# Moving the last kept residual to the scalar engine, splitting one expert-weight reload further, and reordering the final normalisation

A Trainium2 kernel in raw Bass, reviewed for correctness before it was run.

## The reference

~~~python
import math
import jax, jax.numpy as jnp
from jax import lax
import numpy as np
D_MODEL = 1024
BATCH = 1
SEQ = 256
DEPTH = 1
CHUNK = 64
CONV_WIDTH = 1024
CONV_K = 3
SSM_WIDTH = 512
SSM_GROUP = 16
SSM_GROUPS = SSM_WIDTH // SSM_GROUP
SSM_STATE = 64
DT_MIN = 1e-3
DT_MAX = 1e-1
N_BRANCHES = 2
IN_COLS = 3 * CONV_WIDTH + SSM_WIDTH + N_BRANCHES * D_MODEL
N_EXPERT_GROUPS = 4
EXPERTS_PER_GROUP = 8
N_EXPERTS = N_EXPERT_GROUPS * EXPERTS_PER_GROUP
EXPERT_FF = 512
TOP_K_INNER = 2
EPS = 1e-6
kernel_name = "hybrid_conv_s5_hiermoe_block"
def rms_norm(x, g):
    xf = x.astype(jnp.float32)
    y = xf * lax.rsqrt(jnp.mean(xf * xf, axis=-1, keepdims=True) + EPS)
    return (y * g.astype(jnp.float32)).astype(x.dtype)
def short_conv_branch(xc, bg, cg, conv_w, conv_b, w_out):
    v = cg * xc
    y = lax.conv_general_dilated(
        v, conv_w.astype(v.dtype), window_strides=(1,), padding=[(CONV_K - 1, 0)],
        dimension_numbers=("NWC", "WIO", "NWC"), feature_group_count=CONV_WIDTH)
    y = y + conv_b
    return (bg * y) @ w_out
def _ssm_combine(e1, e2):
    a1, s1 = e1
    a2, s2 = e2
    return a1 * a2, a2 * s1 + s2
def s5_branch(u, a_re, a_im, log_dt, b_re, b_im, c_re, c_im, d_skip, w_glu_a, w_glu_b):
    bsz, length, _ = u.shape
    f32 = jnp.float32
    uf = u.astype(f32).reshape(bsz, length, SSM_GROUPS, SSM_GROUP)
    lam = lax.complex(a_re.astype(f32), a_im.astype(f32))
    dt = jnp.exp(log_dt.astype(f32))[:, None]
    a_bar = jnp.exp(lam * dt)
    b = lax.complex(b_re.astype(f32), b_im.astype(f32))
    b_bar = ((a_bar - 1.0) / lam)[..., None] * b
    bu = lax.complex(jnp.einsum("gnh,blgh->blgn", b_bar.real, uf),
                     jnp.einsum("gnh,blgh->blgn", b_bar.imag, uf))
    a_seq = jnp.broadcast_to(a_bar[None, None], bu.shape)
    _, states = lax.associative_scan(_ssm_combine, (a_seq, bu), axis=1)
    y = (jnp.einsum("ghn,blgn->blgh", c_re.astype(f32), states.real)
         - jnp.einsum("ghn,blgn->blgh", c_im.astype(f32), states.imag))
    y = y.reshape(bsz, length, SSM_WIDTH) + d_skip.astype(f32) * u.astype(f32)
    y = jax.nn.gelu(y).astype(u.dtype)
    return (y @ w_glu_a) * jax.nn.sigmoid(y @ w_glu_b)
def hier_moe(h, w_route_group, b_route_group, w_route_expert, b_route_expert,
             w_gate, w_up, w_down):
    bsz, length, d = h.shape
    t = bsz * length
    hf = h.reshape(t, d)
    f32 = jnp.float32
    pg = jax.nn.softmax((hf @ w_route_group + b_route_group).astype(f32), axis=-1)
    pg_top, g_idx = lax.top_k(pg, 1)
    le = (hf @ w_route_expert + b_route_expert).astype(f32).reshape(t, N_EXPERT_GROUPS, EXPERTS_PER_GROUP)
    le_sel = jnp.take_along_axis(le, g_idx[:, :, None], axis=1)[:, 0]
    pe = jax.nn.softmax(le_sel, axis=-1)
    pe_top, e_idx = lax.top_k(pe, TOP_K_INNER)
    pe_top = pe_top / jnp.sum(pe_top, axis=-1, keepdims=True)
    weights = pg_top * pe_top
    expert_ids = g_idx * EXPERTS_PER_GROUP + e_idx
    combine = jnp.sum(jax.nn.one_hot(expert_ids, N_EXPERTS, dtype=f32) * weights[..., None], axis=1)
    out = jnp.zeros((t, d), f32)
    for e in range(N_EXPERTS):
        a = jax.nn.silu(hf @ w_gate[e]) * (hf @ w_up[e])
        out = out + combine[:, e:e + 1] * (a @ w_down[e]).astype(f32)
    return out.astype(h.dtype).reshape(bsz, length, d)
def setup_inputs(seed: int = 0) -> dict:
    key = jax.random.key(seed)
    ks = jax.random.split(key, 24)
    f32 = jnp.float32
    nrm = lambda k, shape, scale: jax.random.normal(k, shape, f32) * scale
    L_, D = DEPTH, D_MODEL
    G, N, H = SSM_GROUPS, SSM_STATE, SSM_GROUP
    return {
        "x": nrm(ks[0], (BATCH, SEQ, D), 1.0),
        "norm_mix": 1.0 + nrm(ks[1], (L_, D), 0.01),
        "w_in": nrm(ks[2], (L_, D, IN_COLS), D ** -0.5),
        "conv_w": nrm(ks[3], (L_, CONV_K, 1, CONV_WIDTH), CONV_K ** -0.5),
        "conv_b": nrm(ks[4], (L_, CONV_WIDTH), 0.01),
        "w_conv_out": nrm(ks[5], (L_, CONV_WIDTH, D), CONV_WIDTH ** -0.5),
        "ssm_a_re": -0.5 + nrm(ks[6], (L_, G, N), 0.01),
        "ssm_a_im": jnp.pi * jnp.arange(N, dtype=f32)[None, None, :] + nrm(ks[7], (L_, G, N), 0.01),
        "ssm_log_dt": jax.random.uniform(ks[8], (L_, G), f32, math.log(DT_MIN), math.log(DT_MAX)),
        "ssm_b_re": nrm(ks[9], (L_, G, N, H), (2 * H) ** -0.5),
        "ssm_b_im": nrm(ks[10], (L_, G, N, H), (2 * H) ** -0.5),
        "ssm_c_re": nrm(ks[11], (L_, G, H, N), (2 * N) ** -0.5),
        "ssm_c_im": nrm(ks[12], (L_, G, H, N), (2 * N) ** -0.5),
        "ssm_d": nrm(ks[13], (L_, SSM_WIDTH), 1.0),
        "w_glu_a": nrm(ks[14], (L_, SSM_WIDTH, D), SSM_WIDTH ** -0.5),
        "w_glu_b": nrm(ks[15], (L_, SSM_WIDTH, D), SSM_WIDTH ** -0.5),
        "gate_bias": nrm(ks[16], (L_, N_BRANCHES, D), 0.01),
        "w_o": nrm(ks[17], (L_, D, D), D ** -0.5),
        "norm_ffn": 1.0 + nrm(ks[18], (L_, D), 0.01),
        "w_route_group": nrm(ks[19], (L_, D, N_EXPERT_GROUPS), D ** -0.5),
        "b_route_group": nrm(ks[20], (L_, N_EXPERT_GROUPS), 0.01),
        "w_route_expert": nrm(ks[21], (L_, D, N_EXPERTS), D ** -0.5),
        "b_route_expert": nrm(ks[22], (L_, N_EXPERTS), 0.01),
        "w_gate": nrm(jax.random.fold_in(ks[23], 0), (L_, N_EXPERTS, D, EXPERT_FF), D ** -0.5),
        "w_up": nrm(jax.random.fold_in(ks[23], 1), (L_, N_EXPERTS, D, EXPERT_FF), D ** -0.5),
        "w_down": nrm(jax.random.fold_in(ks[23], 2), (L_, N_EXPERTS, EXPERT_FF, D), EXPERT_FF ** -0.5),
        "norm_final": 1.0 + nrm(jax.random.fold_in(ks[23], 3), (D,), 0.01),
    }
def reference(x, norm_mix, w_in, conv_w, conv_b, w_conv_out, ssm_a_re, ssm_a_im, ssm_log_dt,
              ssm_b_re, ssm_b_im, ssm_c_re, ssm_c_im, ssm_d, w_glu_a, w_glu_b, gate_bias, w_o,
              norm_ffn, w_route_group, b_route_group, w_route_expert, b_route_expert,
              w_gate, w_up, w_down, norm_final):
    bsz, length, d = x.shape
    c0, c1, c2, c3 = CONV_WIDTH, 2 * CONV_WIDTH, 3 * CONV_WIDTH, 3 * CONV_WIDTH + SSM_WIDTH
    for l in range(DEPTH):
        h = rms_norm(x, norm_mix[l])
        p = h @ w_in[l]
        xc, bg, cg, u, gl = p[..., :c0], p[..., c0:c1], p[..., c1:c2], p[..., c2:c3], p[..., c3:]
        gates = jax.nn.sigmoid(gl.reshape(bsz, length, N_BRANCHES, d) + gate_bias[l])
        ya = short_conv_branch(xc, bg, cg, conv_w[l], conv_b[l], w_conv_out[l])
        yb = s5_branch(u, ssm_a_re[l], ssm_a_im[l], ssm_log_dt[l], ssm_b_re[l], ssm_b_im[l],
                       ssm_c_re[l], ssm_c_im[l], ssm_d[l], w_glu_a[l], w_glu_b[l])
        mixed = gates[..., 0, :] * ya + gates[..., 1, :] * yb
        x = x + mixed @ w_o[l]
        h2 = rms_norm(x, norm_ffn[l])
        x = x + hier_moe(h2, w_route_group[l], b_route_group[l], w_route_expert[l],
                         b_route_expert[l], w_gate[l], w_up[l], w_down[l])
    return rms_norm(x, norm_final)
_drawn_inputs = setup_inputs
def setup_inputs(seed=0):
    import zlib
    import numpy as np
    out = dict(_drawn_inputs(seed))
    spreads = {}
    factors = {'conv_b': 3.541,
     'ssm_a_re': 64.0,
     'ssm_log_dt': 16.452,
     'ssm_b_re': 25.32,
     'ssm_b_im': 17.075,
     'ssm_c_im': 12.059,
     'gate_bias': 8.0,
     'norm_ffn': 2.712,
     'b_route_group': 3.612,
     'b_route_expert': 8.0,
     'norm_final': 34.49,
     'ssm_a_im': 4.196,
     'ssm_c_re': 8.0}
    for name, (base, spread) in spreads.items():
        noise = np.random.default_rng([zlib.crc32(name.encode()), seed]).standard_normal(out[name].shape)
        drawn = base * np.exp(spread * noise) if base else spread * noise
        out[name] = __import__('jax').numpy.asarray(drawn.astype(out[name].dtype))
    for name, factor in factors.items():
        out[name] = (out[name] * factor).astype(out[name].dtype)
    return out
~~~

## The kernel before

This version passed the check below.

Parts that the change does not touch are left out, as marked.

~~~python
from contextlib import ExitStack
import concourse.bass as bass
from concourse import mybir
D = 1024
T = 256
P = 128
KD = D // P
TB = T // P
SSM = 512
YB = SSM // P
GROUPS, STATE, GH = 32, 64, 16
ST = GROUPS * STATE // P
NEG, EG, NE = 4, 8, 32
FF = 512
KF = FF // P
EPS = 1e-6
UNIT = 4096
RING = 8
MIX_RING = 7
NEIGHBOURS = (RING, RING + 1, 3, 4, 5, 6, RING + 3, 0, 1, 2, MIX_RING, RING + 2)
MIX_UNITS = 17
U_PIECES = 4
U_LANDS = ((0, 1), (1, 1), (2, 1), (3, 1), (4, 2), (6, 2))
X_LANDS = ((0, 1), (1, 1), (2, 2), (4, 2), (6, 2))
MEAN_AFTER = 4
U_BANKS = (4, 5, 6, 7)
SLOTS = 32
PACK = P // SLOTS
PACKS = NE // PACK
PACK_UNITS = 12
ROUNDS = T // SLOTS
OVER_AT = 2
HEAD = 5
HEAD_PIECES = 6
LAST_COLUMNS = ((2, 0, 512), (3, 512, 256), (1, 768, 256))
LAST_DOWN = ((0, 0, 2), (0, 2, KF), (1, 0, KF), (2, 0, KF - 1), (2, KF - 1, KF))
# ... lines 37 to 43 left out
UNITS = expert_units_in_order()
TRANSFERS = [(v, 1) for v in range(PACK_UNITS + 4)]
# ... lines 46 to 48 left out
UNSELECTED = 1.0e4
TWO_PI = 6.283185307179586
PI_HI, PI_MID = 6.28125, 0.0019350051879882812
PI_LO = TWO_PI - PI_HI - PI_MID
ROUNDER = 12582912.0
PI_CLAMP = 3.1415925
EULER = 2.718281828459045
MASKED = -1.0e30
R_GMIX, R_ARE, R_AIM, R_LOGDT, R_CONVW, R_CONVB, R_GATEB, R_SSMD, R_GFFN, N_COLS = \
    0, 8, 24, 40, 56, 80, 88, 104, 108, 116
N_LOGITS = NEG + NE
STATES_KEPT = 6
GATE_LAG = 2
# ... lines 62 to 84 left out
def block_kernel(nc, x_in, x_columns, columns, mix, s5_b, s5_c, norm_ffn, route_w, route_b, first, middle, last_slices, last_left, last_third, last_most, last_least,
# ... lines 86 to 89 left out
    ALU = mybir.AluOpType
    ACT = mybir.ActivationFunctionType
    AX = mybir.AxisListType
    SCHEDULE = mixer_schedule()
    ctx = ExitStack()
    with ctx:
        def sb(name, shape, dt=f32):
            return ctx.enter_context(nc.sbuf_tensor(name, shape, dt))
        def sem(name):
            return ctx.enter_context(nc.semaphore(name))
# ... lines 100 to 124 left out
        most = sb("most", [P, 1], i32)
        def region(name, n, flat=None):
            if flat is None:
                flat = sb(name, [P, n])
            def view(at, *shape):
                size = 1
                for d in shape:
# ... lines 132 to 196 left out
        BT = s5_region(0, YB, 2, P)
        CT = s5_region(1024, 2, YB, P)
        sprod = s5_region(2048, 2, 2, T)
        lowT = s5_region(3072, 2, ST, 16)
        highT = s5_region(3584, 2, ST, 16)
        extra1 = s5_region(0, UNIT)
        rot_region = region("rot_region", UNIT, slot_memory(RING + 0))
        rot = rot_region(0, 2, 2, 4, T)
        extra0 = rot_region(0, UNIT)
        bank = [ctx.enter_context(nc.psum_tensor(f"bank{i}", [P, 512], f32)) for i in range(8)]
        loaded = [sem(f"loaded{i}") for i in range(RING)]
        extra_in = [sem(f"extra_in{i}") for i in range(4)]
        units_used = sem("units_used")
        expert_units = sem("expert_units")
        x_in_s = [sem(f"x_in{i}") for i in range(TB)]
        cols_in = sem("cols_in")
        b_in = sem("b_in")
        c_in = sem("c_in")
        route_in = sem("route_in")
        ffn_in = sem("ffn_in")
        head_in = sem("head_in")
        left_half = sem("left_half")
        right_half = sem("right_half")
        gate_half = sem("gate_half")
        fin_in = sem("fin_in")
        unit_row_ready = sem("unit_row_ready")
        fin_psum = sem("fin_psum")
        fin_ready = sem("fin_ready")
        consts = sem("consts")
        pool_step = sem("pool_step")
        act_step = sem("act_step")
        dve_step = sem("dve_step")
        sumsq = sem("sumsq")
        meansq = sem("meansq")
        rstd = sem("rstd")
        x_cols_in = [sem(f"x_cols_in{k}") for k, _ in X_LANDS]
        u_in = [sem(f"u_in{k}") for k, _ in U_LANDS]
        h_raw_ready = sem("h_raw_ready")
        square_step = sem("square_step")
        square_psum = sem("square_psum")
# ... lines 237 to 263 left out
        gb_psum = sem("gb_psum")
        gb_ready = sem("gb_ready")
        glu_psum = sem("glu_psum")
        glu_sig = sem("glu_sig")
        mixed_ready = sem("mixed_ready")
        wo_psum = sem("wo_psum")
        x2_ready = sem("x2_ready")
        xg_pool = sem("xg_pool")
        h2_ready = sem("h2_ready")
        wr_ready = sem("wr_ready")
        hot_ready = sem("hot_ready")
        x2T_psum = sem("x2T_psum")
        x2T_act = sem("x2T_act")
        x2_kept = sem("x2_kept")
        logits_psum = sem("logits_psum")
        residual_psum = sem("residual_psum")
        group_sum = sem("group_sum")
        weight_ready = sem("weight_ready")
        expin_ready = sem("expin_ready")
        exp_ready = sem("exp_ready")
        member_ready = sem("member_ready")
        rank_psum = sem("rank_psum")
        most_ready = sem("most_ready")
        rank_ready = sem("rank_ready")
        first_sel = sem("first_sel")
        sel_ready = [sem("sel_ready"), sem("over_sel_ready")]
        wsel_ready = [sem("wsel_ready"), sem("over_wsel_ready")]
        gather_psum = [sem("gather_psum"), sem("over_gather_psum")]
        wselT_psum = [sem("wselT_psum"), sem("over_wselT_psum")]
        wselT_ready = [sem("wselT_ready"), sem("over_wselT_ready")]
        xT_act = [sem("xT_act"), sem("over_xT_act")]
# ... lines 295 to 308 left out
        over_slots = sem("over_slots")
        over_done = sem("over_done")
        moe_psum = sem("moe_psum")
        fg_ready = sem("fg_ready")
        left_ready = sem("left_ready")
        out_act = sem("out_act")
        out_dve = sem("out_dve")
        stored = sem("stored")
        SLOT_ORDER = [RING, RING + 1] + [u % MIX_RING for u in range(MIX_UNITS - MIX_RING, MIX_UNITS - 2)] + \
                     [RING + 3, MIX_RING] + [u % MIX_RING for u in range(MIX_UNITS - 2, MIX_UNITS)] + [RING + 2]
        slots = [(slot_memory(i), loaded[i]) for i in range(RING)]
        slots += list(zip((extra0, extra1, extra2, extra3), extra_in))
        assert sorted(NEIGHBOURS) == sorted(SLOT_ORDER)
        LEFT, RIGHT, TOKENS = (len(SLOT_ORDER) - i for i in (3, 2, 1))
        HALF = UNIT // 2
        FURTHER = {LEFT: 1, RIGHT: 2, TOKENS: 3, PACK_UNITS: 1, PACK_UNITS + 1: 1}
        def slot_of(v):
            return SLOT_ORDER[v] if v < len(SLOT_ORDER) else NEIGHBOURS[v % len(NEIGHBOURS)]
        def transfer_of(v):
            return next((first, n) for first, n in TRANSFERS if first <= v < first + n)
        def units_before(pk, what=None):
            return sum(p < pk or (p == pk and what is not None and w in what) for p, w, _ in UNITS)
        def mix_slot(u):
            return slot_memory(u % MIX_RING)
        def transfers_to(slot, units):
            return sum(u % MIX_RING == slot for u in units if u != U_U)
        def last_mix_unit(slot):
            return max(u for u in range(MIX_UNITS) if u % MIX_RING == slot)
        def mix_loaded(eng, u):
            eng.wait_ge(loaded[u % MIX_RING], 16 * transfers_to(u % MIX_RING, range(u + 1)))
        def w8(u):
            return mix_slot(u).rearrange("p (k n) -> p k n", k=KD)
        U_U, U_PARTS, U_CO, U_GLU, U_WO = 0, {"x": 1, "b": 2, "c": 3, "ga": 4, "gb": 5}, 11, (13, 14), (15, 16)
        def glu_half(u):
            return mix_slot(u).rearrange("p (i k n) -> p i k n", i=2, k=4)
        PIECES = ((0, 0, 512, 4), (0, 512, 512, 5), (1, 0, 512, 6), (1, 512, 384, 7), (1, 896, 128, 0))
        TURNED_BANKS, LOGIT_BANKS, RANK_BANKS = (0, 1, 2, 3, 2), (3, 1), (3, 1)
        KEPT = 3
        LAST = len(PIECES) - 1
# ... lines 348 to 354 left out
        ACT_BANK, Y_BANK, CO_BANKS = 0, 3, (0, 2, 1)
# ... lines 356 to 369 left out
        GATHER_PARTS, GATHER_BANKS = ((0,), (1, 2, 3), (4, 5, 6, 7)), (0, 2, 3)
# ... lines 371 to 379 left out
        def _(sp):
# ... lines 381 to 419 left out
            def load_expert_units(v, n):
# ... lines 421 to 429 left out
                sp.dma_start(all_slots[:, place:place + n, :].rearrange("p i n -> p (i n)"),
                             rows[:, UNIT * (at % 4):UNIT * (at % 4 + n)]).then_inc(slots[taken[0]][1], 16)
            def load_expert_unit(v):
                dst, landed = slots[slot_of(v)]
# ... lines 434 to 441 left out
                elif slot_of(v) < RING:
                    sp.wait_ge(units_used, last_mix_unit(slot_of(v)) + 1)
                sp.dma_start(dst[:, 0:src.shape[1]], src).then_inc(landed, 16)
            def load_left():
                dst, landed = slots[slot_of(LEFT)]
                src = expert_source(*UNITS[LEFT])
                sp.wait_ge(left_half, 1)
                sp.dma_start(dst[:, 0:HALF], src[:, 0:HALF]).then_inc(landed, 16)
                load_head(3, 0, head_fourth[0])
                sp.wait_ge(wo_psum, KEPT)
                sp.dma_start(dst[:, HALF:UNIT], src[:, HALF:UNIT]).then_inc(landed, 16)
            def load_right():
                dst, landed = slots[slot_of(RIGHT)]
                src, at = expert_source(*UNITS[RIGHT]), PIECES[LAST - 1][2] * KD // 2
                sp.wait_ge(xg_pool, KEPT)
                load_head(0, 0, head[:, 0, :])
                sp.wait_ge(right_half, 1)
                sp.dma_start(dst[:, 0:at], src[:, 0:at]).then_inc(landed, 16)
                load_second_tokens()
                sp.wait_ge(wo_psum, LAST)
                sp.dma_start(dst[:, HALF:HALF + at], src[:, HALF:HALF + at]).then_inc(landed, 16)
                sp.wait_ge(wo_psum, LAST + 1)
                sp.dma_start(dst.rearrange("p (h n) -> p h n", h=2)[:, :, at:HALF],
                             src.rearrange("p (h n) -> p h n", h=2)[:, :, at:HALF]).then_inc(landed, 16)
                load_head(3, FF // 2, head_fourth[1])
            def load_tokens_part(c0, c1):
                dst, landed = slots[slot_of(TOKENS)]
                sp.dma_start(dst[:, c0:c1], expert_source(*UNITS[TOKENS])[:, c0:c1]).then_inc(landed, 16)
            def pieces_kept(n):
                sp.wait_ge(sumsq, n)
                sp.wait_ge(xg_pool, n)
                sp.wait_ge(x2T_psum, n)
                sp.wait_ge(x2_kept, n)
            def load_first_tokens():
                sp.wait_ge(gb_psum, KD)
                load_tokens_part(TB * D + 4 * P, UNIT)
                pieces_kept(2)
                load_tokens_part(0, D)
            def load_second_tokens():
                pieces_kept(KEPT)
                load_tokens_part(D, D + 512)
            def load_last_tokens():
                sp.wait_ge(logits_psum, TB)
                load_head(4, 0, head_fifth)
                sp.wait_ge(residual_psum, 1)
                load_tokens_part(D + 512, TB * D + 4 * P)
            def load_head(r, c0, place):
                sp.dma_start(place, second_gate[:, FF * r + c0:FF * r + c0 + place.shape[1]]).then_inc(head_in, 16)
            def load_halves(v):
                dst, landed = slots[slot_of(v)]
                first_unit = v - PACK_UNITS
                at = (HEAD + KD * first_unit) * FF
                sp.wait_ge(gate_half, first_unit + 1)
                sp.dma_start(dst[:, HALF:UNIT], second_gate[:, at:at + HALF]).then_inc(landed, 16)
                sp.wait_ge(expert_units, first_unit + 1)
                sp.dma_start(dst[:, 0:HALF], second_gate[:, at + HALF:at + UNIT]).then_inc(landed, 16)
            def load_shifted(v):
                dst, landed = slots[slot_of(v)]
                first_unit = v - PACK_UNITS
                at = (HEAD + KD * first_unit) * FF
                n = min(UNIT, PACK * UNIT - at)
                sp.wait_ge(expert_units, first_unit + 1)
                sp.dma_start(dst[:, 0:n], second_gate[:, at:at + n]).then_inc(landed, 16)
            def over_load():
                with sp.Fori(1, ROUNDS) as rnd:
                    with sp.If(most_r > rnd * SLOTS):
                        with sp.Fori(0, PACKS) as it:
                            base = ((rnd - 1) * PACKS + it + 1) * PACK_UNITS
                            sp.wait_ge(over_units, base)
                            for w in range(PACK_UNITS):
                                e = w % PACK
                                view, landed = ((gate_v, over_gate), (up_v, over_up), (down_v, over_down))[w // PACK]
                                if w == 2 * PACK:
                                    sp.wait_ge(over_units, base + PACK)
                                sp.dma_start(slots[w % (2 * PACK)][0].rearrange("p (e n) -> p e n", e=1),
                                             view[:, bass.ds(it * PACK + e, 1), :]).then_inc(landed, 16)
            sp.wait_ge(s_ready, ST)
            sp.wait_ge(q_used, ST)
# ... lines 520 to 547 left out
            for b in range(TB):
                sp.wait_ge(out_dve, b + 1)
                sp.wait_ge(out_act, b + 1)
                sp.dma_start(out[0, b * P:(b + 1) * P, :], o_sb[:, b, :]).then_inc(stored, 16)
            sp.wait_ge(stored, 16 * TB)
        @block.gpsimd
        def _(pool):
# ... lines 555 to 583 left out
            nc.gpsimd.iota(slot_low[:], pattern=[[1, SLOTS]], base=-int(UNSELECTED), channel_multiplier=0,
                           allow_small_or_imprecise_dtypes=True).then_inc(slots_moved, 1)
            def output_matrices():
                k_re, k_im, minus_re, minus_im = (s5c[:, i, :].unsqueeze(2).to_broadcast([P, ST, 2 * GH]) for i in (14, 15, 12, 13))
# ... lines 588 to 614 left out
            nc.gpsimd.tensor_tensor(wr[:], wr[:], cols[:, R_GFFN:R_GFFN + KD].unsqueeze(2).to_broadcast([P, KD, N_LOGITS]),
                                    ALU.mult).then_inc(wr_ready, 1)
            def times_gain(i):
                pool.wait_ge(x2_ready, i + 1)
                nc.gpsimd.tensor_tensor(*scaled_piece(i), ALU.mult).then_inc(xg_pool, 1)
            def norm_factor(b):
                pool.wait_ge(meansq, 1 + b)
                nc.gpsimd.tensor_tensor(stat[:, 4 + b:5 + b], stat[:, 2 + b:3 + b], halfneg[:, 0:1], ALU.pow).then_inc(rstd, 1)
            pool.wait_ge(ffn_in, 16)
            times_gain(0)
# ... lines 625 to 633 left out
            for b in range(TB):
                pool.wait_ge(meansq, 1 + TB + b)
                nc.gpsimd.tensor_tensor(stat[:, 4 + b:5 + b], stat[:, 2 + b:3 + b], halfneg[:, 0:1], ALU.pow).then_inc(rstd, 1)
        @block.scalar
        def _(act):
# ... lines 639 to 657 left out
            def main(what, n):
                if what == "x":
                    act.wait_ge(xbc_psum, 3 * n + 1)
                    if n >= 2:
                        act.wait_ge(z_ready, n - 1)
                    nc.scalar.activation(xs[:, n % 2, :], bank[ACT_BANK][:, 0:T], ACT.Copy).then_inc(xs_ready, 1)
                elif what == "ga":
                    act.wait_ge(ga_psum, n + 1)
# ... lines 666 to 680 left out
            for b in range(TB):
                act.dma_start(x_sb[:, b, :], x_in[0, b * P:(b + 1) * P, :]).then_inc(x_in_s[b], 16)
            act.dma_start(g_ffn, norm_ffn.to_broadcast([P, D])).then_inc(ffn_in, 16)
            for n in range(KD):
# ... lines 685 to 688 left out
            def square_piece(i):
                b, c0, n, _ = PIECES[i]
                act.wait_ge(x2_ready, i + 1)
                if i:
                    act.wait_ge(sumsq, i)
                nc.scalar.activation(x2_junk[:, 0:n], x_sb[:, b, c0:c0 + n], ACT.Square,
                                     accum_out=stat[:, 6 + i:7 + i]).then_inc(sumsq, 1)
            def keep_turned(i):
                act.wait_ge(x2T_psum, i + 1)
                nc.scalar.activation(*turned_tokens(i), ACT.Copy).then_inc(x2T_act, 1)
            def norm_block(b, pieces):
                act.wait_ge(rstd, 1 + b)
                act.wait_ge(xg_pool, pieces)
                nc.scalar.activation(h2[:, b], h2[:, b], ACT.Copy, scale=stat[:, 4 + b:5 + b]).then_inc(h2_ready, 1)
            def keep_x2(i):
                b, c0, n, to = PIECES[i]
                act.wait_ge(x2_ready, i + 1)
                nc.scalar.activation(bank[to][:, 0:n], x_sb[:, b, c0:c0 + n], ACT.Copy).then_inc(x2_kept, 1)
            for i in range(KEPT):
                square_piece(i)
                keep_turned(i)
                if i < KEPT - 1:
                    keep_x2(i)
            norm_block(0, 2)
            keep_x2(KEPT - 1)
            for i in range(KEPT, len(PIECES)):
                square_piece(i)
                keep_turned(i)
            norm_block(1, LAST + 1)
            def route_exponentials():
                act.wait_ge(expin_ready, 2)
                nc.scalar.activation(group_exp, group_shifted, ACT.Exp).then_inc(exp_ready, 1)
                nc.scalar.activation(rs[:, 9, :], rs[:, 8, :], ACT.Exp).then_inc(exp_ready, 1)
            def keep_weights(o, done, from_bank):
                act.wait_ge(wselT_psum[o], done)
                nc.scalar.activation(wselT, bank[from_bank][:, 0:TB * P].rearrange("p (b t) -> p b t", b=TB),
                                     ACT.Copy).then_inc(wselT_ready[o], 1)
            def expert_pack(o, done, gate_used, routing=False):
                for part in range(2):
                    if part == 1 and routing:
                        route_exponentials()
                    elif part == 1:
                        keep_weights(o, done, 1)
                    act.wait_ge(gather_psum[o], done * 3 - 2 + part)
                    nc.scalar.activation(*gathered(part), ACT.Copy).then_inc(xT_act[o], 1)
                if routing:
                    keep_weights(o, done, 2)
                act.wait_ge(*gate_used)
                nc.scalar.activation(silu, bank[0][:], ACT.Silu).then_inc(silu_ready[o], 1)
                if o == 0 and done == OVER_AT:
                    act.dma_start(g_fin[0:1, :], norm_final.unsqueeze(0)).then_inc(fin_in, 16)
                act.wait_ge(actT_psum[o], done)
                nc.scalar.activation(actT, bank[0][:].rearrange("p (c s) -> p c s", c=KF),
                                     ACT.Copy).then_inc(actT_ready[o], 1)
                act.wait_ge(down_psum[o], done * 2 - 1)
                nc.scalar.activation(y_sb[:, 0:512], bank[2][:], ACT.Copy).then_inc(y_act[o], 1)
            def over_experts():
                with act.Fori(1, ROUNDS) as rnd:
# ... lines 747 to 754 left out
            for pk in range(OVER_AT):
                expert_pack(0, pk + 1, gate_used(pk), routing=pk == 0)
                if pk == 1:
                    for h in range(2):
                        act.wait_ge(fin_psum, h + 1)
                        nc.scalar.activation(g_fin[:, 512 * h:512 * h + 512], bank[h][:], ACT.Copy).then_inc(fin_ready, 1)
            act.wait_ge(most_ready, 1)
            most_r = act.value_load(most[0:1, 0:1], min_val=0, max_val=T)
# ... lines 763 to 769 left out
            for part, (_, at, n) in enumerate(LAST_COLUMNS):
                for b in range(TB):
                    i = TB * part + b
                    act.wait_ge(moe_psum, i + 1)
                    nc.scalar.activation(junk[:, i, 0:n], bank[4 + 2 * b + at // 512][:, at % 512:at % 512 + n], ACT.Square,
                                         accum_out=stat[:, 6 + i:7 + i]).then_inc(sumsq, 1)
            for b in range(TB):
                act.wait_ge(rstd, 3 + b)
                act.wait_ge(fg_ready, b + 1)
                nc.scalar.activation(o_sb[:, b, 0:512], o_sb[:, b, 0:512], ACT.Copy, scale=stat[:, 4 + b:5 + b]).then_inc(out_act, 1)
        @block.vector
        def _(dve):
# ... lines 782 to 786 left out
            V = nc.vector
# ... lines 788 to 846 left out
            link(V.tensor_tensor(c(15), c(12), c(9), ALU.mult))
            V.tensor_scalar(s5c[:, 12:14, :], s5c[:, 14:16, :], -1.0, None, ALU.mult).then_inc(k_ready, 1)
            for n in range(YB):
                dve.wait_ge(u_psum, n + 1)
# ... lines 851 to 967 left out
            def add_piece(i):
                b, c0, n, from_bank = PIECES[i]
                dve.wait_ge(wo_psum, i + 1)
                V.tensor_tensor(x_sb[:, b, c0:c0 + n], bank[from_bank][:, 0:n], x_sb[:, b, c0:c0 + n], ALU.add).then_inc(x2_ready, 1)
            def first_share(i, b):
                dve.wait_ge(sumsq, i + 1)
                V.tensor_scalar(stat[:, b:b + 1], stat[:, 6 + i:7 + i], 1.0 / D, EPS, ALU.mult, ALU.add).then_inc(left_ready, 1)
            def add_share(i, to, b, earlier, done):
                dve.wait_ge(sumsq, i + 1)
                dve.wait_ge(left_ready, earlier)
                V.tensor_scalar(stat[:, to:to + 1], stat[:, 6 + i:7 + i], 1.0 / D, stat[:, b:b + 1], ALU.mult, ALU.add).then_inc(done, 1)
            def route(b):
                def scalar(i):
                    return rs[:, i, b:b + 1]
                dve.wait_ge(rstd, 1 + b)
                dve.wait_ge(logits_psum, b + 1)
                link(V.scalar_tensor_tensor(lg[:, b, :], bank[LOGIT_BANKS[b]][:, 0:N_LOGITS], stat[:, 4 + b:5 + b], br[:],
# ... lines 985 to 1045 left out
            def exponents():
                V.tensor_tensor(group_shifted, lg[:, :, 0:NEG], per_token(rs[:, 0, :], NEG), ALU.subtract).then_inc(expin_ready, 1)
                V.tensor_tensor(rs[:, 8, :], top[:, :, 1], top[:, :, 0], ALU.subtract).then_inc(expin_ready, 1)
            def expert_pack(o, done, number, rank_of, weight_of, weighted=None, whole=True):
                shape = [P, TB, PACK, SLOTS]
                if weighted is None:
# ... lines 1052 to 1080 left out
            def over_experts():
                V.tensor_scalar(over_no, slot_no[:], float(SLOTS), None, ALU.add).then_inc(over_slots, 1)
                with dve.Fori(1, ROUNDS) as rnd:
                    with dve.If(most_r > rnd * SLOTS):
                        with dve.Fori(0, PACKS) as it:
                            dve.wait_ge(over_slots, rnd)
                            experts = bass.ds(it * PACK, PACK)
                            expert_pack(1, (rnd - 1) * PACKS + it + 1, over_no, rank[:, :, experts], weight[:, :, experts])
                        V.tensor_scalar(over_no, over_no, float(SLOTS), None, ALU.add).then_inc(over_slots, 1)
            for pk in range(OVER_AT):
                main_pack(pk)
# ... lines 1092 to 1098 left out
            def keep_columns(part):
                from_bank, at, n = LAST_COLUMNS[part]
                dve.wait_ge(down_psum[0], 2 * PACKS - 1 + part)
                V.tensor_copy(y_sb[:, at:at + n], bank[from_bank][:, 0:n]).then_inc(y_dve[0], 1)
            def share(part, b):
                i = TB * part + b
                to = stat[:, b:b + 1] if part < 2 else stat[:, 2 + b:3 + b]
                dve.wait_ge(sumsq, LAST + 1 + i + 1)
                if part:
                    dve.wait_ge(left_ready, 3 + TB * (part - 1) + b + 1)
                V.tensor_scalar(to, stat[:, 6 + i:7 + i], 1.0 / D, stat[:, b:b + 1] if part else EPS,
                                ALU.mult, ALU.add).then_inc(left_ready if part < 2 else meansq, 1)
            def times_gain(part, b):
                _, at, n = LAST_COLUMNS[part]
                V.tensor_tensor(o_sb[:, b, at:at + n], bank[4 + 2 * b + at // 512][:, at % 512:at % 512 + n], g_fin[:, at:at + n],
                                ALU.mult).then_inc(fg_ready, 1)
            keep_columns(1)
            for part in range(2):
                for b in range(TB):
                    share(part, b)
                    times_gain(part, b)
            keep_columns(2)
            for b in range(TB):
                share(2, b)
            dve.wait_ge(fg_ready, 2 * TB)
            for b in range(TB):
                dve.wait_ge(rstd, 3 + b)
                V.tensor_scalar(o_sb[:, b, 512:768], o_sb[:, b, 512:768], stat[:, 4 + b:5 + b], None, ALU.mult)
                V.scalar_tensor_tensor(o_sb[:, b, 768:D], bank[4 + 2 * b + 1][:, 256:512], stat[:, 4 + b:5 + b], g_fin[:, 768:D],
                                       ALU.mult, ALU.mult).then_inc(out_dve, 1)
        @block.tensor
        def _(pe):
            pe.sem_inc(over_units, PACK_UNITS)
            MM = nc.tensor.matmul
            def keep_clock(to, n):
                for _ in range(n):
                    MM(bank[to][:, 0:P], ident[:], ident[:], start=True, stop=True)
            pe.wait_ge(consts, 1)
            keep_clock(1, 5)
            owed = [0]
            def project(dst, w, n, rhs, done, kn=KD, arrives=None):
                for k in range(kn):
                    if arrives is not None:
                        pe.wait_ge(arrives, k + 1)
                    ins = MM(dst, w[:, k, n * P:(n + 1) * P], rhs[:, k, :], start=k == 0, stop=k == kn - 1)
                    if k == 0 and owed[0]:
                        ins.then_inc(units_used, owed[0])
                        owed[0] = 0
                return ins.then_inc(done, 1)
            lands = [k for k, _ in U_LANDS]
            for k in range(KD):
# ... lines 1150 to 1157 left out
                if k == MEAN_AFTER:
                    pe.wait_ge(square_step, 2 * U_PIECES)
                    MM(bank[1][:, 0:T], ones[:], square_sum[:, 0:T], start=True, stop=True).then_inc(square_psum, 1)
            owed[0] += 1
            def main(what, n):
# ... lines 1163 to 1300 left out
            project_out(2, range(4, KD))
            project_out(3, range(4))
            turn_tokens(2)
            pe.wait_ge(member_ready, 1)
            MM(bank[RANK_BANKS[0]][:, 0:NE], upper16[:], member[:, 0, :], start=True, stop=True).then_inc(rank_psum, 1)
            project_out(3, range(4, KD))
            route_product(2, slice(0, 3))
            project_out(4, range(4))
            pe.wait_ge(rank_ready, 1)
            turn_tokens(3)
            project_out(4, range(4, KD))
            route_product(3)
            turn_tokens(LAST)
            route_product(2, slice(3, 4))
            route_product(LAST)
            MM(bank[7][:], ident[:], x_sb[:, 1, 512:D], start=True, stop=True).then_inc(residual_psum, 1)
            def part_of(k):
                return GATHER_PARTS.index(next(p for p in GATHER_PARTS if k in p))
            def gather_place(k):
                part = part_of(k)
                at = (k - GATHER_PARTS[part][0]) * P
                return bank[GATHER_BANKS[part]][:, at:at + P]
            def first_gather(ks, b):
                for k in ks:
                    ins = MM(gather_place(k), h2[:, b, k, :], sel[:, b].rearrange("p e s -> p (e s)"),
                             start=b == 0 and k == GATHER_PARTS[part_of(k)][0], stop=b == 1, skip_group_check=True)
                    if b == 1 and k == GATHER_PARTS[part_of(k)][-1]:
                        ins.then_inc(gather_psum[0], 1)
            pe.wait_ge(first_sel, 1)
            pe.wait_ge(h2_ready, 1)
            first_gather(range(KD), 0)
            pe.wait_ge(member_ready, TB)
            MM(bank[RANK_BANKS[1]][:, NE:2 * NE], ones16[:], member[:, 0, :], start=True, stop=False)
            MM(bank[RANK_BANKS[1]][:, NE:2 * NE], ones16[:], member[:, 1, :], start=False, stop=True)
            MM(bank[RANK_BANKS[1]][:, 0:NE], ones16[:], member[:, 0, :], start=True, stop=False)
            MM(bank[RANK_BANKS[1]][:, 0:NE], upper16[:], member[:, 1, :], start=False, stop=True).then_inc(rank_psum, 1)
            def expert_view(slot, n):
                return slots[slot][0][:, 0:PACK * n].rearrange("p (e n) -> p e n", e=PACK)
# ... lines 1339 to 1377 left out
            def second_gate_row(of_expert, e, k):
# ... lines 1379 to 1383 left out
                return (of_expert[q // KD][:, FF * row:FF * row + FF],)
            def whole_gate_up(o, done, to, of_expert, row_of=None):
                for k in range(KD):
                    for e in range(PACK):
# ... lines 1388 to 1401 left out
            def rest_of_tokens(o, done):
                gather(o, (3, 4, 5, 6, 7))
                pe.wait_ge(wselT_ready[o], done)
            def whole_pack(o, done, units, loaded_of, gate_row=None):
                tokens_in(o, done)
                rest_of_tokens(o, done)
# ... lines 1408 to 1418 left out
            def first_pack():
# ... lines 1420 to 1422 left out
                for k in range(KD):
                    if k == 1:
                        first_gather(range(2, 6), 1)
                        pe.wait_ge(xT_act[0], 2)
                    if k == 2:
                        first_gather(range(6, KD), 1)
                    if k == 4:
                        pe.wait_ge(xT_dve[0], 1)
                    if k == 6:
                        turn_weights(0, 1, 2)
                    wt = slots[expert_loaded(k)][0].rearrange("p (i e n) -> p i e n", i=2, e=PACK)
                    for i in range(2):
                        if k == 0 and i == 1:
                            pe.wait_ge(most_ready, 1)
                        for e in range(PACK):
                            ins = MM(bank[i][quarter(e), :], xT[:, k, quarter(e)], wt[:, 1 - i, e, :], start=k == 0, stop=k == KD - 1)
                        if i == 0 and k < 2:
                            ins.then_inc(gate_half, 1)
                        if k == KD - 1:
                            ins.then_inc(up_psum[0], 1)
                    if k < KD - 1:
                        ins.then_inc(expert_units, 1)
                pe.wait_ge(up_psum[0], 2)
                pe.sem_inc(expert_units, 1)
                turn_act(0, 1)
                for c in range(KF):
                    wt = expert_view(expert_loaded(8 + c), D)
                    down_rows(0, c, wt)
                    if c < KF - 1:
                        keep_clock(0, 9)
                pe.wait_ge(down_psum[0], 2)
                pe.sem_inc(expert_units, 1)
                pe.wait_ge(wselT_ready[0], 1)
                pe.wait_ge(x2_kept, KEPT)
                combine(0, 1)
            def down_rows(o, c, wt):
                for h in range(2):
                    for e in range(PACK):
                        ins = MM(bank[2 + h][quarter(e), :], actT[:, c, quarter(e)], wt[:, e, 512 * h:512 * h + 512],
                                 start=c == 0, stop=c == KF - 1)
                    if c == KF - 1:
                        ins.then_inc(down_psum[o], 1)
                if c < KF - 1:
                    ins.then_inc(expert_units, 1)
            def add_to_tokens(part):
                _, at, n = LAST_COLUMNS[part]
                for b in range(TB):
                    MM(bank[4 + 2 * b + at // 512][:, at % 512:at % 512 + n], wselT[:, b, :], y_sb[:, at:at + n],
                       start=False, stop=True, skip_group_check=True).then_inc(moe_psum, 1)
            def last_gate_up():
                first = units_before(PACKS - 1)
# ... lines 1474 to 1494 left out
            def last_down():
                first = units_before(PACKS - 1, ("pair",))
                for i, (part, c0, c1) in enumerate(LAST_DOWN):
# ... lines 1498 to 1511 left out
                    if i == 2:
                        pe.wait_ge(y_dve[0], PACKS)
                        add_to_tokens(1)
                pe.wait_ge(fg_ready, 2 * TB)
                pe.wait_ge(y_dve[0], PACKS + 1)
                add_to_tokens(2)
# ... lines 1518 to 1538 left out
            def spread_gain():
                pe.wait_ge(fin_in, 16)
                pe.wait_ge(unit_row_ready, 1)
                for h in range(2):
                    MM(bank[h][:], unit_row, g_fin[0:1, 512 * h:512 * h + 512], start=True, stop=True).then_inc(fin_psum, 1)
                pe.wait_ge(fin_ready, 2)
            pe.wait_ge(h2_ready, TB)
# ... lines 1546 to 1560 left out
def laid_out(inputs):
# ... lines 1562 to 1591 left out
    route_b = np.tile(np.concatenate([one["b_route_group"], one["b_route_expert"]]), (P, 1))
# ... lines 1593 to 1612 left out
def kernel(**inputs):
# ... lines 1614 to 1618 left out
    for name, laid in laid_out(inputs).items():
        a = np.ascontiguousarray(laid)
        arrays[f"in_{name}"] = a
        args.append(nc.dram_tensor(f"in_{name}", a.shape, mybir.dt.from_np(a.dtype), kind="ExternalInput").ap())
    args.append(nc.dram_tensor("out_dram", (1, T, D), mybir.dt.float32, kind="ExternalOutput").ap())
# ... lines 1624 to 1627 left out
~~~

## The change

The tensor engine is relieved of the identity product that placed the second token block's right half in bank 7. The scalar engine copies it there instead, as it already does for banks 4 to 6, and `x2_kept` carries the extra step to the loader and to the first `combine`. The first reloaded gate unit now starts after two experts' matmuls instead of four, signalled by `first_quarter`, so its weights arrive sooner. At the tail, the first block's last columns take their gain while the second block's statistic is still being formed, so one multiply finishes that block's right half.

~~~diff
--- before.py
+++ after.py
@@ -217,8 +217,9 @@
         head_in = sem("head_in")
         left_half = sem("left_half")
         right_half = sem("right_half")
         gate_half = sem("gate_half")
+        first_quarter = sem("first_quarter")
         fin_in = sem("fin_in")
         unit_row_ready = sem("unit_row_ready")
         fin_psum = sem("fin_psum")
         fin_ready = sem("fin_ready")
@@ -275,9 +276,8 @@
         x2T_psum = sem("x2T_psum")
         x2T_act = sem("x2T_act")
         x2_kept = sem("x2_kept")
         logits_psum = sem("logits_psum")
-        residual_psum = sem("residual_psum")
         group_sum = sem("group_sum")
         weight_ready = sem("weight_ready")
         expin_ready = sem("expin_ready")
         exp_ready = sem("exp_ready")
@@ -320,9 +320,9 @@
         slots += list(zip((extra0, extra1, extra2, extra3), extra_in))
         assert sorted(NEIGHBOURS) == sorted(SLOT_ORDER)
         LEFT, RIGHT, TOKENS = (len(SLOT_ORDER) - i for i in (3, 2, 1))
         HALF = UNIT // 2
-        FURTHER = {LEFT: 1, RIGHT: 2, TOKENS: 3, PACK_UNITS: 1, PACK_UNITS + 1: 1}
+        FURTHER = {LEFT: 1, RIGHT: 2, TOKENS: 3, PACK_UNITS: 2, PACK_UNITS + 1: 1}
         def slot_of(v):
             return SLOT_ORDER[v] if v < len(SLOT_ORDER) else NEIGHBOURS[v % len(NEIGHBOURS)]
         def transfer_of(v):
             return next((first, n) for first, n in TRANSFERS if first <= v < first + n)
@@ -482,18 +482,24 @@
                 load_tokens_part(D, D + 512)
             def load_last_tokens():
                 sp.wait_ge(logits_psum, TB)
                 load_head(4, 0, head_fifth)
-                sp.wait_ge(residual_psum, 1)
+                sp.wait_ge(x2_kept, KEPT + 1)
                 load_tokens_part(D + 512, TB * D + 4 * P)
             def load_head(r, c0, place):
                 sp.dma_start(place, second_gate[:, FF * r + c0:FF * r + c0 + place.shape[1]]).then_inc(head_in, 16)
             def load_halves(v):
                 dst, landed = slots[slot_of(v)]
                 first_unit = v - PACK_UNITS
                 at = (HEAD + KD * first_unit) * FF
-                sp.wait_ge(gate_half, first_unit + 1)
-                sp.dma_start(dst[:, HALF:UNIT], second_gate[:, at:at + HALF]).then_inc(landed, 16)
+                if first_unit == 0:
+                    sp.wait_ge(first_quarter, 1)
+                    sp.dma_start(dst[:, HALF:HALF + HALF // 2], second_gate[:, at:at + HALF // 2]).then_inc(landed, 16)
+                    sp.wait_ge(gate_half, 1)
+                    sp.dma_start(dst[:, HALF + HALF // 2:UNIT], second_gate[:, at + HALF // 2:at + HALF]).then_inc(landed, 16)
+                else:
+                    sp.wait_ge(gate_half, first_unit + 1)
+                    sp.dma_start(dst[:, HALF:UNIT], second_gate[:, at:at + HALF]).then_inc(landed, 16)
                 sp.wait_ge(expert_units, first_unit + 1)
                 sp.dma_start(dst[:, 0:HALF], second_gate[:, at + HALF:at + UNIT]).then_inc(landed, 16)
             def load_shifted(v):
                 dst, landed = slots[slot_of(v)]
@@ -713,8 +719,9 @@
             keep_x2(KEPT - 1)
             for i in range(KEPT, len(PIECES)):
                 square_piece(i)
                 keep_turned(i)
+            nc.scalar.activation(bank[7][:], x_sb[:, 1, 512:D], ACT.Copy).then_inc(x2_kept, 1)
             norm_block(1, LAST + 1)
             def route_exponentials():
                 act.wait_ge(expin_ready, 2)
                 nc.scalar.activation(group_exp, group_shifted, ACT.Exp).then_inc(exp_ready, 1)
@@ -1117,16 +1124,18 @@
                 for b in range(TB):
                     share(part, b)
                     times_gain(part, b)
             keep_columns(2)
-            for b in range(TB):
-                share(2, b)
-            dve.wait_ge(fg_ready, 2 * TB)
-            for b in range(TB):
-                dve.wait_ge(rstd, 3 + b)
-                V.tensor_scalar(o_sb[:, b, 512:768], o_sb[:, b, 512:768], stat[:, 4 + b:5 + b], None, ALU.mult)
-                V.scalar_tensor_tensor(o_sb[:, b, 768:D], bank[4 + 2 * b + 1][:, 256:512], stat[:, 4 + b:5 + b], g_fin[:, 768:D],
-                                       ALU.mult, ALU.mult).then_inc(out_dve, 1)
+            share(2, 0)
+            times_gain(2, 0)
+            share(2, 1)
+            dve.wait_ge(fg_ready, 2 * TB + 1)
+            dve.wait_ge(rstd, 3)
+            V.tensor_scalar(o_sb[:, 0, 512:D], o_sb[:, 0, 512:D], stat[:, 4:5], None, ALU.mult).then_inc(out_dve, 1)
+            dve.wait_ge(rstd, 4)
+            V.tensor_scalar(o_sb[:, 1, 512:768], o_sb[:, 1, 512:768], stat[:, 5:6], None, ALU.mult)
+            V.scalar_tensor_tensor(o_sb[:, 1, 768:D], bank[7][:, 256:512], stat[:, 5:6], g_fin[:, 768:D],
+                                   ALU.mult, ALU.mult).then_inc(out_dve, 1)
         @block.tensor
         def _(pe):
             pe.sem_inc(over_units, PACK_UNITS)
             MM = nc.tensor.matmul
@@ -1312,9 +1321,8 @@
             route_product(3)
             turn_tokens(LAST)
             route_product(2, slice(3, 4))
             route_product(LAST)
-            MM(bank[7][:], ident[:], x_sb[:, 1, 512:D], start=True, stop=True).then_inc(residual_psum, 1)
             def part_of(k):
                 return GATHER_PARTS.index(next(p for p in GATHER_PARTS if k in p))
             def gather_place(k):
                 part = part_of(k)
@@ -1435,8 +1443,10 @@
                         if k == 0 and i == 1:
                             pe.wait_ge(most_ready, 1)
                         for e in range(PACK):
                             ins = MM(bank[i][quarter(e), :], xT[:, k, quarter(e)], wt[:, 1 - i, e, :], start=k == 0, stop=k == KD - 1)
+                            if k == 0 and i == 0 and e == PACK // 2 - 1:
+                                ins.then_inc(first_quarter, 1)
                         if i == 0 and k < 2:
                             ins.then_inc(gate_half, 1)
                         if k == KD - 1:
                             ins.then_inc(up_psum[0], 1)
@@ -1452,9 +1462,9 @@
                         keep_clock(0, 9)
                 pe.wait_ge(down_psum[0], 2)
                 pe.sem_inc(expert_units, 1)
                 pe.wait_ge(wselT_ready[0], 1)
-                pe.wait_ge(x2_kept, KEPT)
+                pe.wait_ge(x2_kept, KEPT + 1)
                 combine(0, 1)
             def down_rows(o, c, wt):
                 for h in range(2):
                     for e in range(PACK):
~~~

## The check

The check is the build for the chip, then a run in the instruction-level simulator with its race detector on. The run must end, and the outputs must be finite and agree with the reference within bounds. The ways it can end:

A. it passes
B. a data race: two accesses to the same memory (SBUF, PSUM or DRAM) that nothing orders, a PSUM bank conflict among them
C. a semaphore race: a wait that different increments can meet, or an increment or clear that is not ordered with a wait and can change what the wait sees
D. deadlock or hang: instructions wait on each other for ever, whether the build finds the cycle, the simulator stops, or the run times out
E. NaN or inf turns up in an output or on the way
F. wrong values: finite, but they differ from the reference by more than the check allows
G. a read of memory that was never written or still holds another tile's data, or an access out of bounds
H. the build refuses the kernel: no space, an operand or instruction that the hardware rules do not allow, or a check of the builder such as low-precision accumulation
I. the chip stops the program with an error

## The review, before the run

**Reload of unit 12.** `slot_of(12)` is `NEIGHBOURS[0]`, which is `RING`, the slot of unit 0.
- In `first_pack`, k=0 and i=0 read `wt[:, 1, e, :]`, columns 2048 to 4095, 512 per expert. `first_quarter` rises on e=1, when columns 2048..3071 are finished, and those are the ones the first DMA overwrites.
- The second DMA writes 3072..4095 after `gate_half` 1, and the third writes 0..2047 after `expert_units` 1.
- Source offsets are `at`, `at + 1024` and `at + 2048`, contiguous as before.
- There are now three DMAs instead of two, and `FURTHER[PACK_UNITS]` goes from 1 to 2. This matches RIGHT (three DMAs, 2) and TOKENS (four DMAs, 3). `expert_loaded` is not shown, but a wait for the full total stays sound.
- The e=1 instruction carries no other increment.

**Tail on the vector engine.**
- `share(2, 0)` waits for `sumsq` 10. The scalar engine has then read bank 5, after `moe_psum` 5, so `times_gain(2, 0)` collides with nobody there. The tensor engine may still be writing bank 7.
- `fg_ready` is 4 after parts 0 and 1, which is what the tensor engine waits for. It becomes 5 before the in-place scaling, and `2 * TB + 1` is 5.
- `rstd` 3 and 4 follow `meansq` 3 and 4. No cycle appears.
- `out_dve` still reaches 1 and then 2. Block 0 is (bank × gain) × factor, the same product in another order.

**Ordering of the new bank 7 copy.**
- It reads `x_sb[:, 1, 512:D]`. `square_piece(3)` and `square_piece(4)` have already waited for `x2_ready` 4 and 5.
- Those waits also put it after `add_piece(3)`'s read of bank 7.
- `x2_kept` totals 3 + 1 = 4. `combine(0, 1)` and `load_last_tokens` both wait for `KEPT + 1`.
- The loader's `logits_psum` wait still covers the tensor engine's earlier reads. No race and no deadlock found.

**Written-bits of bank 7, the least trusted place.** The removed line `MM(bank[7][:], ident[:], x_sb[:, 1, 512:D], start=True, stop=True)` did two jobs. It stored the residual, and it set the written-bits on all 512 columns. The scalar copy does only the first.

The Trainium skill's page "PSUM — Partial Sum Buffer" says that scalar and vector writes leave these bits alone. A starting matmul clears them over the whole 2 KiB bank of the quadrants it writes, and a non-starting matmul overwrites where the bit is clear.

Banks 4 to 6 are safe under `keep_x2`, because their output projections are 512 columns wide: `(0, 0, 512, 4), (0, 512, 512, 5), (1, 0, 512, 6)`. Bank 7 is not: the table has `(1, 512, 384, 7), (1, 896, 128, 0)`. Piece 3 starts a group in bank 7, which clears the bank and sets only columns 0..383. Piece 4 goes to bank 0. No visible line writes bank 7 columns 384..511 from the tensor engine before `combine`.

`combine` is not shown. It must add onto banks 4 to 6 without a start, as `add_to_tokens` does with `start=False`. On bank 7 columns 384..511 its first matmul would replace the residual, and later packs would add onto that. Tokens 128..255 would lose x2 in model columns 896..1023. Their sum of squares is also taken from these banks, so the scale of those whole rows shifts. Everything stays finite.

The simulator evidently models bank-wide clearing. `first_gather` starts only the first k of each bank and lets the other column blocks overwrite with `start=False`. That worked before in banks 2 and 3, which already held other products.

The remaining doubts are that `project_out` is hidden and might touch columns 384..511, or that the simulator might set bits on a scalar write. Nothing visible supports either.

**Numerics and build.** The copy is fp32 into PSUM with 512 columns, which is legal. One semaphore is added and one removed.

Chances: A 12%, B 4%, C 2%, D 1%, E 0.5%, F 79%, G 0.5%, H 0.5%, I 0.5%.

Forecast: F

## The result

The version gave wrong values.

~~~text
output 0 (1, 256, 1024): relative error 9.738e-02 (under 2e-2 is asked for); farthest at (0, 196, 931): -41.89784622192383 for 30.777606964111328
~~~

## The repair

A later version passed the same check. Against the failing version:

~~~diff
--- before.py
+++ after.py
@@ -269,18 +269,19 @@
         mixed_ready = sem("mixed_ready")
         wo_psum = sem("wo_psum")
         x2_ready = sem("x2_ready")
         xg_pool = sem("xg_pool")
         h2_ready = sem("h2_ready")
         wr_ready = sem("wr_ready")
         hot_ready = sem("hot_ready")
         x2T_psum = sem("x2T_psum")
         x2T_act = sem("x2T_act")
+        residual_psum = sem("residual_psum")
         x2_kept = sem("x2_kept")
         logits_psum = sem("logits_psum")
         group_sum = sem("group_sum")
         weight_ready = sem("weight_ready")
         expin_ready = sem("expin_ready")
         exp_ready = sem("exp_ready")
         member_ready = sem("member_ready")
         rank_psum = sem("rank_psum")
         most_ready = sem("most_ready")
@@ -477,19 +478,19 @@
                 load_tokens_part(TB * D + 4 * P, UNIT)
                 pieces_kept(2)
                 load_tokens_part(0, D)
             def load_second_tokens():
                 pieces_kept(KEPT)
                 load_tokens_part(D, D + 512)
             def load_last_tokens():
                 sp.wait_ge(logits_psum, TB)
                 load_head(4, 0, head_fifth)
-                sp.wait_ge(x2_kept, KEPT + 1)
+                sp.wait_ge(residual_psum, 1)
                 load_tokens_part(D + 512, TB * D + 4 * P)
             def load_head(r, c0, place):
                 sp.dma_start(place, second_gate[:, FF * r + c0:FF * r + c0 + place.shape[1]]).then_inc(head_in, 16)
             def load_halves(v):
                 dst, landed = slots[slot_of(v)]
                 first_unit = v - PACK_UNITS
                 at = (HEAD + KD * first_unit) * FF
                 if first_unit == 0:
                     sp.wait_ge(first_quarter, 1)
@@ -714,19 +715,18 @@
                 square_piece(i)
                 keep_turned(i)
                 if i < KEPT - 1:
                     keep_x2(i)
             norm_block(0, 2)
             keep_x2(KEPT - 1)
             for i in range(KEPT, len(PIECES)):
                 square_piece(i)
                 keep_turned(i)
-            nc.scalar.activation(bank[7][:], x_sb[:, 1, 512:D], ACT.Copy).then_inc(x2_kept, 1)
             norm_block(1, LAST + 1)
             def route_exponentials():
                 act.wait_ge(expin_ready, 2)
                 nc.scalar.activation(group_exp, group_shifted, ACT.Exp).then_inc(exp_ready, 1)
                 nc.scalar.activation(rs[:, 9, :], rs[:, 8, :], ACT.Exp).then_inc(exp_ready, 1)
             def keep_weights(o, done, from_bank):
                 act.wait_ge(wselT_psum[o], done)
                 nc.scalar.activation(wselT, bank[from_bank][:, 0:TB * P].rearrange("p (b t) -> p b t", b=TB),
                                      ACT.Copy).then_inc(wselT_ready[o], 1)
@@ -1316,18 +1316,19 @@
             route_product(2, slice(0, 3))
             project_out(4, range(4))
             pe.wait_ge(rank_ready, 1)
             turn_tokens(3)
             project_out(4, range(4, KD))
             route_product(3)
             turn_tokens(LAST)
             route_product(2, slice(3, 4))
             route_product(LAST)
+            MM(bank[7][:], ident[:], x_sb[:, 1, 512:D], start=True, stop=True).then_inc(residual_psum, 1)
             def part_of(k):
                 return GATHER_PARTS.index(next(p for p in GATHER_PARTS if k in p))
             def gather_place(k):
                 part = part_of(k)
                 at = (k - GATHER_PARTS[part][0]) * P
                 return bank[GATHER_BANKS[part]][:, at:at + P]
             def first_gather(ks, b):
                 for k in ks:
                     ins = MM(gather_place(k), h2[:, b, k, :], sel[:, b].rearrange("p e s -> p (e s)"),
@@ -1457,19 +1458,19 @@
                 turn_act(0, 1)
                 for c in range(KF):
                     wt = expert_view(expert_loaded(8 + c), D)
                     down_rows(0, c, wt)
                     if c < KF - 1:
                         keep_clock(0, 9)
                 pe.wait_ge(down_psum[0], 2)
                 pe.sem_inc(expert_units, 1)
                 pe.wait_ge(wselT_ready[0], 1)
-                pe.wait_ge(x2_kept, KEPT + 1)
+                pe.wait_ge(x2_kept, KEPT)
                 combine(0, 1)
             def down_rows(o, c, wt):
                 for h in range(2):
                     for e in range(PACK):
                         ins = MM(bank[2 + h][quarter(e), :], actT[:, c, quarter(e)], wt[:, e, 512 * h:512 * h + 512],
                                  start=c == 0, stop=c == KF - 1)
                     if c == KF - 1:
                         ins.then_inc(down_psum[o], 1)
                 if c < KF - 1:
~~~

## Which parts matter

Each of these was run through the same check:

- only the part of the repair at lines 723 to 723 (from `nc.scalar.activation(bank[7][:], x_sb[:, 1, 512:D], ACT.Copy).then_inc`) of the failing version: deadlocked ("DeadlockException: Deadlock detected! / simulate(): machine quiescent with 49 timeline(s) still parked — deadlock: /   core 0 I-144: parked on SemWait { wait: SyncWait { sync_type: semaphore, id: 191, ant_name: Some("x2_kept"), wait_mode: sem_ge_imm, wait_value: Some(4), wait_reg: None }, receive_overhead_ns: 0 }")
- the repair without its part at lines 486 to 486 (from `sp.wait_ge(x2_kept, KEPT + 1)`) of the failing version: deadlocked ("DeadlockException: Deadlock detected! / simulate(): machine quiescent with 49 timeline(s) still parked — deadlock: /   core 0 I-144: parked on SemWait { wait: SyncWait { sync_type: semaphore, id: 192, ant_name: Some("x2_kept"), wait_mode: sem_ge_imm, wait_value: Some(4), wait_reg: None }, receive_overhead_ns: 0 }")
- the repair without its part at lines 723 to 723 (from `nc.scalar.activation(bank[7][:], x_sb[:, 1, 512:D], ACT.Copy).then_inc`) of the failing version: failed with a data race ("PsumBankConflict: PSUM bank conflict (core 0): PE WRITE(bank7) and the earlier Activation WRITE(bank7) both use PSUM bank 7, partitions 0-31, and nothing orders them: the earlier instruction is Activation instruction #67 and engine PE is only synchronized with Activation instructions through #66. Two engines may not access one 2048-byte PSUM bank within the same 32-partition quadrant at the same time, reads included and whether or not their bytes overlap (here partitions 0-127 on Activation and 0-127 on PE): the bank is one single-ported RAM per partitio")
- the repair without its part at lines 1325 to 1325 (from `def part_of(k):`) of the failing version: deadlocked ("DeadlockException: Deadlock detected! / simulate(): machine quiescent with 49 timeline(s) still parked — deadlock: /   core 0 I-144: parked on SemWait { wait: SyncWait { sync_type: semaphore, id: 191, ant_name: Some("residual_psum"), wait_mode: sem_ge_imm, wait_value: Some(1), wait_reg: None }, receive_overhead_ns: 0 }")
- the repair without its part at lines 1466 to 1466 (from `pe.wait_ge(x2_kept, KEPT + 1)`) of the failing version: deadlocked ("DeadlockException: Deadlock detected! / simulate(): machine quiescent with 13 timeline(s) still parked — deadlock: /   core 0 I-1543: parked on SemWait { wait: SyncWait { sync_type: semaphore, id: 207, ant_name: Some("gather_psum"), wait_mode: sem_ge_imm, wait_value: Some(6), wait_reg: None }, receive_overhead_ns: 7 }")
- only the part of the repair at lines 278 to 278 (from `x2_kept = sem("x2_kept")`) of the failing version: gave wrong values, as before

## Why

**The fault.** The version replaced `MM(bank[7][:], ident[:], x_sb[:, 1, 512:D], start=True, stop=True)` with `nc.scalar.activation(bank[7][:], x_sb[:, 1, 512:D], ACT.Copy)`. Both put x2 of tokens 128..255, model columns 512..1023, into bank 7. Only the matmul also set the written-bits on all 512 columns of the bank.

A PSUM element takes a non-starting matmul as an addition only where its written-bit is set. Where the bit is clear, the matmul overwrites. A scalar write changes no bits.

**Why bank 7 differs from banks 4 to 6.** In `PIECES`, banks 4, 5 and 6 each serve a 512-column output projection, so their bits cover the whole bank. The scalar copies of `keep_x2` are therefore safe there. Bank 7 serves `(1, 512, 384, 7)`, and the last 128 columns are projected in `(1, 896, 128, 0)`, in bank 0. A start in bank 7 for piece 3 clears the bits of the whole bank, and its matmuls then set only columns 0..383. Columns 384..511 keep clear bits.

**What happens then.**
1. The scalar engine writes all 512 columns of bank 7.
2. `combine(0, 1)` adds the first pack. On columns 0..383 it accumulates. On columns 384..511 it replaces the residual.
3. Later packs accumulate onto that, as `add_to_tokens` does with `start=False`.

For tokens 128..255, x2 is lost in model columns 896..1023. The squares summed for those rows are read from banks 6 and 7, the lost columns included, so the row scale moves as well.

The reported point fits. Token 196 is in the second block, and column 931 is bank 7 column 931 − 512 = 419, which is past 384.

**The repair.** It restores the identity matmul with `residual_psum`, removes the scalar copy, and returns the waits to `residual_psum` 1 in the loader and `KEPT` before `combine`. This is a cure: the matmul again sets the bits for the full bank.

The runs show that four of the five parts depend on one another:
- Removing the copy alone deadlocks. `load_last_tokens` and, later, the tensor engine before `combine` wait for `x2_kept` 4. Only the three `keep_x2` calls remain to raise it.
- The repair without the loader's change, or without the change before `combine`, deadlocks for the same reason. In the latter, by the code, the tensor engine stands at `x2_kept` 4 before `combine(0, 1)`; the printed part of the message does not show that wait. The printed wait for `gather_psum` 6 is on a product of the second pack, which comes after it in the tensor engine's code.
- The repair without the restored matmul deadlocks in the loader on `residual_psum` 1, which nothing raises.
- The repair with the copy left in gives a bank conflict in bank 7, because the matmul does not wait for the copy.
- The semaphore declaration alone changes nothing.

The new `first_quarter` reload, `FURTHER` and the reordered final normalisation stay unchanged in the later version that passed. They have no part in the fault.

**Not settled.** No run changes the bits alone. The bodies of `project_out` and `combine` are left out, so their start flags are inferred from the working banks 4 to 6 and from `add_to_tokens`.

## On a chip

Yes, if the start flags in `project_out` and `combine` are as inferred: a chip would also give wrong numbers and raise no error for it. The Trainium skill's page "PSUM — Partial Sum Buffer" reports, measured on trn2, that scalar writes leave the written-bits alone, that a starting matmul clears them over the whole bank in its quadrants, and that a later non-starting matmul overwrites where they are clear.

## The review in hindsight

The review named the cause and the right letter. The deciding step was to ask what the removed line did besides storing data: "It stored the residual, and it set the written-bits on all 512 columns." It then compared the widths in `PIECES` bank by bank, and found that bank 7 has only 384 projected columns while the banks already using `keep_x2` have 512.

It predicted tokens 128..255 and columns 896..1023, and the reported point (196, 931) lies in that block. It also cleared the three-part reload and the reordered tail with counts, and both survive unchanged in the passing version. It correctly marked `combine` and `project_out` as unseen and supported the simulator's bank-wide clearing from `first_gather`.

## What to carry to other kernels

When a matmul that seeds an accumulator is replaced by a scalar or vector write, account for the written-bits as well as the data. For each bank and 32-partition quadrant, list the columns covered by the last starting matmul there and by the matmuls after it (a transpose of 1- or 2-byte elements clears the bank's bits there as a starting matmul does, and sets none, so list only what comes after it), and check that they include every column the next non-starting matmul is meant to add to. A pattern that works in neighbouring banks is no proof: a narrower projection leaves columns with clear bits. The loss raises no error on the chip, and here only the comparison with the reference showed it.
